# A change to a kernel

A Trainium2 kernel in raw Bass. Each change is traced through the code before it is run; then its result is given, and at the end why.

## The inputs

From the reference program:

~~~python
D_MODEL = 1024
BATCH = 1
SEQ = 256
DEPTH = 2
GRID_W = 64
CTX_LEN = 256
HEAD_DIM = 64
N_Q_HEADS = 12
N_KV_HEADS = 4
Q_PER_KV = N_Q_HEADS // N_KV_HEADS
ATTN_WIDTH = N_Q_HEADS * HEAD_DIM
KV_WIDTH = N_KV_HEADS * HEAD_DIM
N_FOURIER_GROUPS = 4
FOURIER_GROUP_DIM = 64
FOURIER_WIDTH = N_FOURIER_GROUPS * FOURIER_GROUP_DIM
MIX_WIDTH = ATTN_WIDTH + FOURIER_WIDTH
EVEN_IN_WIDTH = ATTN_WIDTH + 2 * KV_WIDTH + FOURIER_WIDTH
EVEN_SPLITS = (ATTN_WIDTH, ATTN_WIDTH + KV_WIDTH, ATTN_WIDTH + 2 * KV_WIDTH)
CONV_WIDTH = D_MODEL
CONV_K = 3
D_FF = 2816
N_EXPERTS = 8
TOP_K = 2
D_EXPERT = 3584
Q_BLOCK = 128
ROPE_THETA = 10000.0
ROPE_AXIS_DIM = HEAD_DIM // 2
NORM_EPS = 1e-6
N_EVEN = (DEPTH + 1) // 2
N_ODD = DEPTH // 2
kernel_name = 'hybrid_fourier_gqa_shortconv_moe_dit'
_drawn_inputs = setup_inputs
def setup_inputs(seed: int = 0) -> dict:
    key = jax.random.key(seed)
    ks = jax.random.split(key, 21)
    D = D_MODEL
    f32 = jnp.float32
    return {
        'x': jax.random.normal(ks[0], (BATCH, SEQ, D), f32),
        'c': jax.random.normal(ks[1], (BATCH, D), f32),
        'ctx': jax.random.normal(ks[2], (BATCH, CTX_LEN, D), f32),
        'c_ctx': jax.random.normal(ks[3], (D,), f32),
        'ada_w': _normal(ks[4], (DEPTH, D, 6 * D), D),
        'ada_b': 0.02 * jax.random.normal(ks[5], (DEPTH, 6 * D), f32),
        'norm_w': 1.0 + 0.05 * jax.random.normal(ks[6], (DEPTH, 4, D), f32),
        'e_w_in': _normal(ks[7], (N_EVEN, D, EVEN_IN_WIDTH), D),
        'e_q_gain': 1.0 + 0.05 * jax.random.normal(ks[8], (N_EVEN, HEAD_DIM), f32),
        'e_k_gain': 1.0 + 0.05 * jax.random.normal(ks[9], (N_EVEN, HEAD_DIM), f32),
        'e_w_out': _normal(ks[10], (N_EVEN, MIX_WIDTH, D), MIX_WIDTH),
        'e_ffn_gate': _normal(ks[11], (N_EVEN, D, D_FF), D),
        'e_ffn_up': _normal(ks[12], (N_EVEN, D, D_FF), D),
        'e_ffn_down': _normal(ks[13], (N_EVEN, D_FF, D), D_FF),
        'o_w_in': _normal(ks[14], (N_ODD, D, 3 * CONV_WIDTH), D),
        'o_conv_w': _normal(ks[15], (N_ODD, CONV_K, CONV_WIDTH), CONV_K),
        'o_w_out': _normal(ks[16], (N_ODD, CONV_WIDTH, D), CONV_WIDTH),
        'o_router': _normal(ks[17], (N_ODD, D, N_EXPERTS), D),
        'o_exp_gate': _normal(ks[18], (N_ODD, N_EXPERTS, D, D_EXPERT), D),
        'o_exp_up': _normal(ks[19], (N_ODD, N_EXPERTS, D, D_EXPERT), D),
        'o_exp_down': _normal(ks[20], (N_ODD, N_EXPERTS, D_EXPERT, D), D_EXPERT),
    }
def setup_inputs(seed=0):
    import zlib
    import numpy as np
    out = dict(_drawn_inputs(seed))
    spreads = {}
    factors = {'e_q_gain': 3.7, 'e_k_gain': 2.891}
    for name, (base, spread) in spreads.items():
        noise = np.random.default_rng([zlib.crc32(name.encode()), seed]).standard_normal(out[name].shape)
        drawn = base * np.exp(spread * noise) if base else spread * noise
        out[name] = jnp.asarray(drawn.astype(out[name].dtype))
    for name, factor in factors.items():
        out[name] = (out[name] * factor).astype(out[name].dtype)
    return out
~~~

## The kernel

This version passes the check below. Parts that the changes do not touch are left out, as marked.

~~~python
from contextlib import ExitStack
import numpy as np
import concourse.bass as bass
from concourse import mybir
P = 128
D = 1024
KD = D // P
SEQ = 256
TB = SEQ // P
CTX = 256
NKB = (SEQ + CTX) // P
HD = 64
NQ, NKV = 12, 4
PAIRS = NQ // 2
AW, KW, FW = NQ * HD, NKV * HD, 256
FG = 64
GRID_W = 64
D_FF = 2816
NF = D_FF // P
E = 8
DE = 3584
NFE = DE // P
EPS = 1e-6
SCALE = HD ** -0.5
RING = 7
UNIT = 4096
BANK = 512
PART = 256
WIDTHS = (64, 96, 128, 144, 160, 192, 256)
WIDE = 2
ARMS = [("a", 64), ("a", 96), ("a", 144), ("b", 96), ("b", 64), ("a", 128), ("a", 160), ("a", 192), ("a", 256)]
FOLLOWS = {ARMS[i][::-1]: ARMS[i + 1] for i in range(len(ARMS) - 1) if ARMS[i][1] in (64, 96)}
COPY_FOR = {64: 128, 96: 64}
TURN_AFTER = 4
BLOCKS = {64: [(0, 64)], 96: [(0, 64), (64, 32)], 128: [(0, 128)], 144: [(0, 128), (128, 32)],
          160: [(0, 128), (128, 32)],
          192: [(0, 128), (128, 64)], 256: [(0, 128), (128, 128)]}
HEAD_ORDER = [h for g in range(2) for i in range(3) for h in (6 * g + i, 6 * g + 3 + i)]
F32 = mybir.dt.float32
I32 = mybir.dt.int32
ALU = mybir.AluOpType
ACT = mybir.ActivationFunctionType
AX = mybir.AxisListType.X
# ... lines 44 to 58 left out
ORDER = stream_order()
AT = {what: n for n, what in enumerate(ORDER)}
BASE = len(ORDER)
GU_UNITS = NFE // 2
PER_EXPERT = GU_UNITS + NFE // 4
UNITS = BASE + E * PER_EXPERT
assert len(WIDTHS) <= 8
HALF = UNIT // 2
HALVES = 2 * PER_EXPERT
HOME = [0, 1, 2, 3, 4, 5, 6, 7, 8, 9, 10, 11, 12, 13, 14, 15,
        0, 1, 2, 3, 6, 7, 8, 9, 10, 11, 12, 13, 14, 15, 4, 5,
        6, 7, 8, 9, 10, 11, 12, 13, 14, 15]
HOMES = max(HOME) + 1
STAYS = [HOME.count(h) for h in range(HOMES)]
STAY = [HOME[:p].count(HOME[p]) for p in range(HALVES)]
LAST_HOME = HOME[HALVES - 1]
BY_HALVES = [u for u in range(PER_EXPERT) if HOME[2 * u] >= 2 * RING or u in (2 * RING // 2 + 1, PER_EXPERT - 2)]
def signals(p):
    return p % 2 == 0 or p // 2 in BY_HALVES
LANDS = [sum(HOME[p] == h and signals(p) for p in range(HALVES)) for h in range(HOMES)]
LAND = [sum(HOME[q] == HOME[p] and signals(q) for q in range(p)) for p in range(HALVES)]
RETURNED = 96
assert len(HOME) == HALVES and HOME[:2 * RING] == list(range(2 * RING))
def ring_slot(home):
    return (BASE + home // 2) % RING
def base_units(s):
    return (BASE - s + RING - 1) // RING
V_C, V_B0, V_G, V_CONV, V_ROUTER, V_END = 0, 16, 32, 64, 88, 152
C_ID, C_ONE, C_REV, C_PICK, C_ROWS, C_POW, C_EXP, C_TOK, C_END = 0, 128, 256, 264, 266, 270, 278, 286, 288
EMPTY = 65536.0
LAYOUTS = [(0, 64), (0, 128), (64, 32), (128, 32), (128, 64), (128, 128)]
def build(nc, stream, x_in, ctx_in, vecs, consts, rope, dft, gains, ada_b, norm_w, late, out):
    ctx = ExitStack()
    with ctx:
        def sb(name, shape, dt=F32):
            return ctx.enter_context(nc.sbuf_tensor(name, shape, dt))
        def sem(name):
            return ctx.enter_context(nc.semaphore(name))
# ... lines 97 to 116 left out
        rows_store = nc.dram_tensor("rows_store", (SEQ, D), F32).ap()
        y_store = nc.dram_tensor("y_store", (SEQ * E, D), F32).ap()
        slot_table = nc.dram_tensor("slot_table", (SEQ * E, 2), F32).ap()
        ps = ctx.enter_context(nc.psum_tensor("ps", [P, 8, BANK], F32))
# ... lines 121 to 167 left out
        before, beats = acc[:, 5632:5760], acc[:, 5760:5888]
# ... lines 169 to 174 left out
        def small(a, n, w):
            return acc[:, 4200 + a:4200 + a + 2 * n].rearrange("p (b e) -> p b e", b=TB)[:, :, 0:w]
# ... lines 177 to 198 left out
        red_ps, red_ok, rows_ok, ada_acc = sem("red_ps"), sem("red_ok"), sem("rows_ok"), sem("ada_acc")
        gu_ps, silu_out, a_ok = sem("gu_ps"), sem("silu_out"), sem("a_ok")
        c_out, z_ok, conv_ps = sem("c_out"), sem("z_ok"), sem("conv_ps")
# ... lines 202 to 216 left out
        def slot(what):
            return ring[:, AT[what] % RING, :]
        def wait_landed(eng, what):
            n = AT[what]
            eng.wait_ge(landed[n % RING], 16 * (n // RING + 1))
        def used_up(ins, what):
            ins.then_inc(used[AT[what] % RING], 1)
        def home_at(home):
            if home >= 2 * RING:
                at = (0, 5 * D)[home - 2 * RING]
                return wide_acc[:, at:at + HALF]
            return ring[:, ring_slot(home), home % 2 * HALF:(home % 2 + 1) * HALF]
        def home_landed(home):
            if home >= 2 * RING:
                return landed_more[home - 2 * RING]
            return (landed_odd if home % 2 else landed)[ring_slot(home)]
        def landed_earlier(home):
            return 0 if home >= 2 * RING or home % 2 else 16 * base_units(ring_slot(home))
        def result(width, b):
            if WIDTHS.index(width) < WIDE:
                return y_slot[:, 0, b * BANK:(b + 1) * BANK]
            return y_slot[:, b, :]
        def pre_stat(norm, b):
            c = 4 * (TB * norm + b)
            return stat[:, c:c + 1], stat[:, c + 1:c + 2], stat[:, c + 2:c + 3]
        def post_stat(norm, b):
            c = 40 + 3 * (TB * norm + b)
            return stat[:, c:c + 1], stat[:, c + 1:c + 2], stat[:, c + 2:c + 3]
        def part_stat(kind, post, b):
            c = 64 + 2 * (6 * kind + TB * post + b)
            return stat[:, c:c + 1], stat[:, c + 1:c + 2]
        HEADS = [4, 4, 4, 4, 8, 8, 4, 4]
# ... lines 249 to 251 left out
        def hcols(i, blk):
            c = sum(HEADS[:blk])
            return hstat[:, i, c:c + HEADS[blk]]
        def y_bank(post, b):
            bank = 2 * b + (4 if post < 3 else 0)
            return ps[:, bank:bank + 2, :]
        def half_order(post, b):
            return (1, 0) if (post, b) == (1, 1) else (0, 1)
        def down_tiles(d):
            n = min(4, NF - 4 * d) // 2
            return slice(4 * d, 4 * d + n), slice(4 * d + n, 4 * d + 2 * n), n
        def down_weights(d):
            w = slot(("down", d)).rearrange("p (k n) -> p k n", k=4)
            n = down_tiles(d)[2]
            return w[:, 0:n, 0:BANK], w[:, 0:n, BANK:D], w[:, n:2 * n, 0:BANK], w[:, n:2 * n, BANK:D]
        def down_tokens(d):
            k1, k2, n = down_tiles(d)
            return kDown[:, k1, 0:P], kDown[:, k2, 0:P], kDown[:, k1, P:SEQ], kDown[:, k2, P:SEQ]
        S1, T1, S2, T2, S4, S3, T3, T4 = range(1, 9)
        DOWNS = -(-NF // 4)
        def sums_at(d, which):
            return 8 * d + which
# ... lines 274 to 279 left out
            def load(n, s):
                sp.dma_start(ring[:, s, :], stream[n, :, :]).then_inc(landed[s], 16)
# ... lines 282 to 293 left out
            def load_part(e, p):
                if p // 2 not in BY_HALVES:
                    if p % 2:
                        sp.dma_start(ring[:, ring_slot(HOME[p]), :], stream[BASE + e * PER_EXPERT + p // 2, :, :],
                                     ).then_inc(landed[ring_slot(HOME[p])], 16)
                    return
                sp.dma_start(home_at(HOME[p]),
                             stream[BASE + e * PER_EXPERT + p // 2, :, p % 2 * HALF:(p % 2 + 1) * HALF],
                             ).then_inc(home_landed(HOME[p]), 16)
# ... lines 303 to 332 left out
        def _(pool):
# ... lines 334 to 382 left out
            def load_list(o):
                s0, n = LAYOUTS[o]
                for r in range(P // n):
                    pool.dma_start(slot_list[n * r:n * (r + 1), o * E:(o + 1) * E, :].rearrange("p e w -> p (e w)"),
                                   by_slot[s0:s0 + n, :]).then_inc(lists_in, 16)
# ... lines 388 to 395 left out
            def fetch_rows(e):
                if e == 1:
                    pool.wait_ge(rows_free, 1)
                pool.wait_ge(gather_ps, 4 * e)
                for b in range(TB):
                    pool.indirect_dma_start(
                        out=xn[:, b, :], out_offset=None, in_=rows_store,
                        in_offset=bass.IndirectOffsetOnAxis(ap=token_at[:, b, e:e + 1], axis=0),
                        bounds_check=SEQ - 1, oob_is_err=False).then_inc(rows_back, 16)
# ... lines 405 to 409 left out
            def fetch_results(dst, j, back):
                for b in range(TB):
                    pool.indirect_dma_start(
                        out=dst[:, b, :], out_offset=None, in_=y_store,
                        in_offset=bass.IndirectOffsetOnAxis(ap=row_at[:, 2 * b + j:2 * b + j + 1], axis=0),
                    ).then_inc(back, 16)
# ... lines 416 to 421 left out
        def _(act):
            links = [0]
            def link(ins):
                links[0] += 1
                ins.then_inc(achain, 1)
                act.wait_ge(achain, links[0])
            def rms(src, junk, st, n):
                link(act.activation(junk, src, ACT.Square, accum_out=st[0]))
                act.activation(st[1], st[0], ACT.Sqrt, bias=eps[:, 0:1], scale=1.0 / n).then_inc(root, 1)
# ... lines 431 to 441 left out
            def take_mod(n):
                act.wait_ge(mod_rows, n + 1)
                act.activation(mod_part[:, n, :], ps[:, 4 + n % 2, :], ACT.Copy).then_inc(mod_part_ok, 1)
            def shift_scale_ctx(h):
                act.wait_ge(mod_ok, h + 1)
                for k in range(KD // 2 * h, KD // 2 * (h + 1)):
                    act.activation(hTc[:, k, :], hTc[:, k, :], ACT.Identity, bias=ab[:, 1, 1, k:k + 1],
                                   scale=ab[:, 1, 0, k:k + 1]).then_inc(hT_act, 1)
# ... lines 450 to 459 left out
            def take_queries(j):
                act.activation(qT[:, 2 * j:2 * j + 2, :].rearrange("p k t -> p (k t)"), ps[:, 4 + j, :],
                               ACT.Copy).then_inc(qT_ok, 1)
# ... lines 463 to 505 left out
            def rms_y(post, b):
                st, part = post_stat(post, b), part_stat(0, post, b)
                h0, h1 = half_order(post, b)
                act.wait_ge(y_ps, 2 * (TB * post + b) + 1)
                act.activation(red_rows if (post, b) == (1, 0) else junk[:, b, 0:BANK], y_bank(post, b)[:, h0, :], ACT.Square, accum_out=part[0]).then_inc(y_sq, 1)
                act.wait_ge(y_sq, 2 * (TB * post + b) + 1)
                act.activation(part[1], part[0], ACT.Identity, bias=eps[:, 0:1], scale=1.0 / D)
                act.wait_ge(y_ps, 2 * (TB * post + b) + 2)
                act.activation(junk[:, b, BANK:D], y_bank(post, b)[:, h1, :], ACT.Square, accum_out=st[0]).then_inc(y_sq, 1)
                act.wait_ge(y_sq, 2 * (TB * post + b) + 2)
                act.activation(st[1], st[0], ACT.Sqrt, bias=part[1], scale=1.0 / D).then_inc(root, 1)
            def squares_x(post, pre, b):
                st, part = pre_stat(pre, b), part_stat(1, post, b)
                act.wait_ge(x_ok, 2 * (TB * post + b) + 1)
                link(act.activation(xn[:, b, 0:BANK], x[:, b, 0:BANK], ACT.Square, accum_out=part[0]))
                act.activation(part[1], part[0], ACT.Identity, bias=eps[:, 0:1], scale=1.0 / D)
                act.wait_ge(x_ok, 2 * (TB * post + b) + 2)
                links[0] += 1
                act.activation(xn[:, b, BANK:D], x[:, b, BANK:D], ACT.Square, accum_out=st[0]).then_inc(achain, 1)
            def root_x(post, pre, b):
                st, part = pre_stat(pre, b), part_stat(1, post, b)
                act.wait_ge(achain, links[0])
                act.activation(st[1], st[0], ACT.Sqrt, bias=part[1], scale=1.0 / D).then_inc(root, 1)
            def post_pre(post, pre):
                for b in range(TB):
                    rms_y(post, b)
                    squares_x(post, pre, b)
                    root_x(post, pre, b)
                    act.wait_ge(xT_ok, TB * pre + b + 1)
                    if pre == 2 and b == 0:
                        act.wait_ge(red_ok, 3)
                    for k in range(KD // 2):
                        act.activation(hT[:, k, b * P:(b + 1) * P], ps[:, 4 + 2 * b, k * P:(k + 1) * P],
                                       ACT.Identity, bias=ab[:, pre, 1, k:k + 1],
                                       scale=ab[:, pre, 0, k:k + 1]).then_inc(hT_act, 1)
            post_pre(0, 2)
            for j in range(NF):
# ... lines 543 to 547 left out
            for j in range(KD):
                act.wait_ge(conv_ps, j + 1)
                if j >= 2:
                    act.wait_ge(z_ok, j - 1)
                act.activation(conv_c[:, j % 2, :], ps[:, 2 * (j % 2), SEQ:2 * SEQ], ACT.Copy).then_inc(c_out, 1)
            for b in range(TB):
# ... lines 554 to 562 left out
            def take_gather(count):
                for k in range(KD // 2):
                    if k % 2 == 0:
                        act.wait_ge(gather_ps, count + k // 2 + 1)
                    act.activation(hTe[:, k, :], ps[:, k // 2, (k % 2) * SEQ:(k % 2 + 1) * SEQ], ACT.Identity,
                                   bias=ab[:, 4, 1, k:k + 1], scale=ab[:, 4, 0, k:k + 1]).then_inc(hTe_act, 1)
# ... lines 569 to 584 left out
                def take_turned(u):
                    act.wait_ge(eT_ps, e * GU_UNITS + u + 1)
                    act.activation(aT_e[:, u, :, :].rearrange("p b n -> p (b n)"), ps[:, 6 + u % 2, :],
                                   ACT.Copy).then_inc(eT_ok, 1)
                def silu_units(wide):
                    for u in range(GU_UNITS):
                        act.wait_ge(e_ps, e * GU_UNITS + u + 1)
                        q = 2 * (u % 2)
                        act.activation(gated_e[:, u % 2, :, :], ps[:, q:q + 2, 0:SEQ], ACT.Silu).then_inc(e_silu, 1)
                        if u and not wide:
                            take_turned(u - 1)
                    if wide:
                        act.sem_inc(eT_ok, GU_UNITS)
                    else:
                        take_turned(GU_UNITS - 1)
# ... lines 600 to 616 left out
                def store_blocks(width):
                    act.wait_ge(ye_act, e * 2 + 4)
                    act.wait_ge(ye_dve, e * 2 + 4)
                    count = 0
                    for b, (s0, n) in enumerate(BLOCKS[width]):
                        cols = D // (P // n)
                        for r in range(P // n):
                            act.dma_start(by_slot[s0:s0 + n, e, r * cols:(r + 1) * cols],
                                          result(width, b)[n * r:n * (r + 1), 0:cols]).then_inc(returned, 16)
                            count += 16
                    if count < RETURNED:
                        act.sem_inc(returned, RETURNED - count)
                def store_from(i):
                    blocks = BLOCKS[WIDTHS[i]]
                    later = [n for n in range(i + 1, len(WIDTHS)) if BLOCKS[WIDTHS[n]] != blocks]
                    if not later:
                        store_blocks(WIDTHS[i])
                        return
                    with act.If_lt(which, later[0]):
                        store_blocks(WIDTHS[i])
                    with act.Else():
                        store_from(later[0])
# ... lines 639 to 644 left out
        def _(dve):
            links = [0]
            def link(ins):
                links[0] += 1
                ins.then_inc(dchain, 1)
                dve.wait_ge(dchain, links[0])
# ... lines 651 to 653 left out
            def norm_rows(src, dst, st):
                roots[0] += 1
                dve.wait_ge(root, roots[0])
                link(dve.reciprocal(st[2], st[1]))
                dve.tensor_scalar(dst, src, st[2], None, ALU.mult).then_inc(xn_ok, 1)
            dve.wait_ge(x_in_s, 16)
            for b in range(TB):
                norm_rows(x[:, b, :], xn[:, b, :], pre_stat(0, b))
            dve.wait_ge(small_in, 32)
            def shift_scale(h):
                ks = slice(KD // 2 * h, KD // 2 * (h + 1))
                dve.wait_ge(mod_sums, h + 1)
                b0 = vec[:, V_B0:V_B0 + 16].rearrange("p (s k) -> p s k", s=2)[:, :, ks]
                link(dve.tensor_tensor(mods0[:, :, ks, :], ps[:, 6, 0:32].rearrange("p (s k v) -> p s k v", s=2, v=2)[:, :, ks, :],
                                       b0.unsqueeze(3).to_broadcast([P, 2, KD // 2, 2]), ALU.add))
                for v in range(2):
                    dve.tensor_copy(ab[:, v, 1, ks], mods0[:, 0, ks, v])
                    last = dve.scalar_tensor_tensor(out=ab[:, v, 0, ks], in0=mods0[:, 1, ks, v], scalar=1.0,
                                                    in1=vec[:, V_G + ks.start:V_G + ks.stop], op0=ALU.add, op1=ALU.mult)
                    if v == 0:
                        link(last)
                        dve.wait_ge(raw_act, 4)
                        for k in range(ks.start, ks.stop):
                            dve.tensor_scalar(hT[:, k, :], hT[:, k, :], ab[:, 0, 0, k:k + 1], ab[:, 0, 1, k:k + 1],
                                              ALU.mult, ALU.add).then_inc(hT_dve, 1)
# ... lines 679 to 747 left out
            for n in range(TB * NQ + 6):
# ... lines 749 to 758 left out
                if 0 <= m < TB * NQ:
                    dve.wait_ge(prob, m + 1)
                    link(dve.reciprocal(att[:, 2, m:m + 1], att[:, 1, m:m + 1]))
                    dve.tensor_scalar(probs[:, m % 4, :], probs[:, m % 4, :], att[:, 2, m:m + 1], None,
                                      ALU.mult).then_inc(norm_p, 1)
                m = n - 6
# ... lines 765 to 768 left out
            def gate_half(i, bank):
                half = gg[:, i // 2, (i % 2) * BANK:(i % 2 + 1) * BANK]
                dve.tensor_tensor(half, half, ps[:, bank, :], ALU.mult).then_inc(red_ok, 1)
            def rows_out(bank):
                dve.tensor_copy(red_rows, ps[:, bank, :]).then_inc(rows_ok, 1)
            def factors(pre, bank, g):
                def blocks(a):
                    return a.rearrange("p (r m) -> p r m", m=4)
                src = ps[:, bank, 0:16].rearrange("p (m r) -> p r m", r=4)
                dve.tensor_copy(blocks(ab[:, pre, 1, :]), src[:, 0:2, :])
                dve.scalar_tensor_tensor(out=blocks(ab[:, pre, 0, :]), in0=src[:, 2:4, :], scalar=1.0,
                                         in1=blocks(vec[:, V_G + KD * g:V_G + KD * (g + 1)]), op0=ALU.add,
                                         op1=ALU.mult).then_inc(red_ok, 1)
# ... lines 782 to 789 left out
            def attention_factors():
                dve.wait_ge(red_ps, 4)
                factors(2, 2, 1)
                dve.wait_ge(red_ok, 3)
            def add_y(post, b):
# ... lines 795 to 802 left out
                for h in range(2):
                    cols = slice(h * BANK, (h + 1) * BANK)
                    dve.scalar_tensor_tensor(out=x[:, b, cols], in0=xn[:, b, cols], scalar=st[2], in1=x[:, b, cols],
                                             op0=ALU.mult, op1=ALU.add).then_inc(x_ok, 1)
            def post_pre(post, pre, last_factors=None, between=None):
                for b in range(TB):
                    if b and between:
                        between()
                    add_y(post, b)
                    norm_rows(x[:, b, :], xn[:, b, :], pre_stat(pre, b))
                    if b == 0 and last_factors is not None:
                        last_factors()
                    dve.wait_ge(xT_ok, TB * pre + b + 1)
                    for k in range(KD // 2, KD):
                        dve.tensor_scalar(hT[:, k, b * P:(b + 1) * P], ps[:, 5 + 2 * b, (k % 4) * P:(k % 4 + 1) * P],
                                          ab[:, pre, 0, k:k + 1], ab[:, pre, 1, k:k + 1], ALU.mult,
                                          ALU.add).then_inc(hT_dve, 1)
            post_pre(0, 2, attention_factors)
# ... lines 821 to 863 left out
            def total(out, in_ps, other):
                return dve.tensor_tensor(out, in_ps, other, ALU.add)
# ... lines 866 to 877 left out
            def second_rows():
                dve.wait_ge(part, 5)
                dve.wait_ge(y_ps, 2 * (TB + 1))
                total(y_other, ps[:, 7, :], y_part).then_inc(u_ok, 1)
                dve.wait_ge(u_ok, 3)
                total(ps[:, 7, :], ps[:, 3, :], y_other).then_inc(y_ps, 1)
                dve.wait_ge(part, 6)
                total(ps[:, 6, :], ps[:, 6, :], y_other).then_inc(y_ps, 1)
            post_pre(1, 3, between=second_rows)
            link(dve.memset(conv_in, 0.0))
            for j in range(KD):
# ... lines 889 to 891 left out
                link(dve.tensor_scalar(conv_s[:, r, :], conv_in[:, r, 0:SEQ], vec[:, V_CONV + j:V_CONV + j + 1],
                                       None, ALU.mult))
                for t in (1, 2):
                    c = V_CONV + KD * t + j
# ... lines 896 to 898 left out
                dve.tensor_tensor(aT[:, j * SEQ:(j + 1) * SEQ], conv_s[:, r, :], ps[:, 2 * r, 0:SEQ],
                                  ALU.mult).then_inc(z_ok, 1)
                if 1 <= j < 7:
                    ada_unit(1, *units1[5 + j])
# ... lines 903 to 937 left out
            link(dve.tensor_reduce(rank, duel.rearrange("p b e h f -> p b e (h f)"), AX, ALU.add))
            dve.tensor_scalar(chosen, rank, 2.0, None, ALU.is_lt).then_inc(chosen_ok, 1)
            dve.tensor_scalar(first, rank, 0.0, None, ALU.is_equal)
            link(dve.tensor_scalar(second, rank, 1.0, None, ALU.is_equal))
            link(dve.tensor_tensor(rank, second, logit, ALU.mult))
            dve.tensor_reduce(rt[:, 1, :], rank, AX, ALU.add)
# ... lines 944 to 948 left out
            for b in range(TB):
                last = dve.tensor_scalar(sel[:, b, 0:P], iota1[:, 0:P], slot_of[:, b, 0:1], None, ALU.is_equal)
            last.then_inc(sel_ok, 1)
            for b in range(TB):
                last = dve.tensor_scalar(sel[:, b, P:SEQ], iota1[:, P:SEQ], slot_of[:, b, 0:1], None, ALU.is_equal)
            last.then_inc(sel_ok, 1)
            count = ps[0:1, 4, 0:E]
            wsum = hstat[0:1, 0, 0:E]
            link(dve.tensor_scalar(wsum, count, float(WIDTHS[0]), None, ALU.is_gt))
            for w in WIDTHS[1:-1]:
                link(dve.scalar_tensor_tensor(out=wsum, in0=count, scalar=float(w), in1=wsum, op0=ALU.is_gt, op1=ALU.add))
# ... lines 960 to 962 left out
            def take_gather(count):
                for k in range(KD // 2, KD):
                    if k % 2 == 0:
                        dve.wait_ge(gather_ps, count + k // 2 + 1)
                    dve.tensor_scalar(hTe[:, k, :], ps[:, k // 2, (k % 2) * SEQ:(k % 2 + 1) * SEQ],
                                      ab[:, 4, 0, k:k + 1], ab[:, 4, 1, k:k + 1], ALU.mult,
                                      ALU.add).then_inc(hTe_dve, 1)
# ... lines 970 to 974 left out
            dve.wait_ge(exp_out, 1)
            link(dve.tensor_scalar(rt[:, 5, :], rt[:, 4, :], 1.0, None, ALU.add))
            link(dve.reciprocal(rt[:, 6, :], rt[:, 5, :]))
            link(dve.tensor_tensor(rt[:, 7, :], rt[:, 4, :], rt[:, 6, :], ALU.mult))
# ... lines 979 to 996 left out
            def next_width():
                dve.reg_alu(widths, widths, 3, ALU.logical_shift_right)
# ... lines 999 to 1015 left out
            with dve.Fori(0, E) as e:
# ... lines 1017 to 1024 left out
                with dve.Else():
                    weigh()
                    dve.wait_ge(y_back, 16 * TB)
                    for b in range(TB):
                        last = dve.tensor_scalar(y_sum[:, b, :], y_sum[:, b, :], rt[:, 6, b:b + 1], None, ALU.mult)
                    link(last)
                    dve.wait_ge(y_more_back, 16 * TB)
# ... lines 1032 to 1043 left out
        def _(pe):
            def turn_rows(src, bank0, order):
                for b in range(TB):
                    pe.wait_ge(xn_ok, order * TB + b + 1)
                    for k in range(KD):
                        last = pe.transpose(ps[:, bank0 + k // 2, (k % 2) * SEQ + b * P:(k % 2) * SEQ + (b + 1) * P],
                                            src[:, b, k * P:(k + 1) * P], ident)
                    last.then_inc(xT_ok, 1)
            def stay_warm(n):
                for _ in range(n):
                    pe.transpose(ps[:, 7, 0:P], ident, ident)
# ... lines 1055 to 1058 left out
            def mod_products(n):
                what = ("mod", (0, 2, 1, 3)[n])
                wait_landed(pe, what)
                w = slot(what).rearrange("p (k n) -> p k n", k=KD)
                for half in range(2):
                    for r in range(4):
                        last = pe.matmul(ps[32 * r:32 * r + 2, 4 + n % 2, :], silu_c[:, 2 * r + half, :],
                                         w[:, 2 * r + half, :], start=(half == 0), stop=(half == 1))
                last.then_inc(mod_rows, 1)
            def mod_columns(n):
                pe.wait_ge(mod_part_ok, n + 1)
                j = (0, 2, 1, 3)[n]
                for m in range(4):
                    c = 2 * (4 * j + m)
                    last = pe.matmul(ps[:, 6, c:c + 2], mod_part[:, n, m * P:(m + 1) * P], pick,
                                     start=True, stop=True)
                    if m == 0:
                        used_up(last, ("mod", j))
                return last
            def project_in(blk, ks):
                unit = ("win", 0 if blk < 4 else 1 if blk < 6 else 2)
                lhs, lhs_ok = (hTc, hT_act) if blk in (2, 3) else (hT, hT_dve)
                b = blk % 2
                w = slot(unit).rearrange("p (k n) -> p k n", k=KD)
                for k in ks:
                    if blk in (0, 2):
                        pe.wait_ge(lhs_ok, k + 1)
                    last = pe.matmul(ps[:, blk, :], lhs[:, k, b * P:(b + 1) * P], w[:, k, :],
                                     start=(k == 0), stop=(k == KD - 1))
                    if k == 0 and blk in (4, 6):
# ... lines 1089 to 1117 left out
            def turn_queries(pairs):
                for i in pairs:
                    for b in range(TB):
                        last = pe.transpose(ps[:, 4 + i // 2, (i % 2) * SEQ + b * P:(i % 2) * SEQ + (b + 1) * P],
                                            q_tok[:, b, i * P:(i + 1) * P], ident)
                last.then_inc(qT_ps, 1)
# ... lines 1124 to 1137 left out
            def scores(n):
                i, b = n // 4, (n // 2) % 2
                for half in range(2):
                    keys = slice(half * SEQ, (half + 1) * SEQ)
                    for a in range(2):
                        rows = slice(a * HD, (a + 1) * HD)
                        last = pe.matmul(ps[:, (n + a) % 4, keys], qT[rows, i, b * P:(b + 1) * P], kT[rows, i // 3, keys],
                                         start=True, stop=True)
                        if half:
                            last.then_inc(score, 1)
# ... lines 1148 to 1187 left out
                        pe.wait_ge(qT_ok, 3)
                    if m == 3:
                        pe.wait_ge(f_ok, 1)
                    if m >= 5:
                        pe.wait_ge(o_ok, m // 2 - 1)
                    for kb in range(NKB):
                        for a in range(2):
                            kv = 2 * (i // 3) + a
                            last = pe.matmul(ps[a * HD:(a + 1) * HD, 6 + b, 0:P], v_tok[:, kb, kv * HD:(kv + 1) * HD],
                                             probsT[:, (m - 1 + a) % 4, kb * P:(kb + 1) * P],
                                             start=(kb == 0), stop=(kb == NKB - 1))
                    last.then_inc(pv, 1)
            pe.wait_ge(ada_acc, 2)
            pe.wait_ge(prob, TB * NQ)
            for i in range(2):
                pe.matmul(ps[:, i, :], ones, acc[:, i * BANK:(i + 1) * BANK], start=True, stop=True).then_inc(red_ps, 1)
            def sum_rows(c, bank, before=None):
                for r in range(4):
                    last = pe.matmul(ps[32 * r:32 * (r + 1), bank, :], ones[:, 0:32],
                                     acc[:, c + r * BANK:c + (r + 1) * BANK], start=True, stop=True)
                    if r == 0 and before:
                        used_up(last, before)
                last.then_inc(red_ps, 1)
            def columns(bank):
                for m in range(4):
                    last = pe.matmul(ps[:, bank, 4 * m:4 * m + 4], red_rows[:, m * P:(m + 1) * P], pick_rows,
                                     start=True, stop=True)
                last.then_inc(red_ps, 1)
            def turn(pre, b, before=None):
                if pre < 4:
                    pe.wait_ge(xn_ok, TB * pre + b + 1)
                else:
                    pe.wait_ge(x_ok, 2 * (TB * 2 + b) + 1)
                rows = xn if pre < 4 else x
                for k in range(KD):
                    if pre == 4 and k == KD // 2:
                        pe.wait_ge(x_ok, 2 * (TB * 2 + b) + 2)
                    last = pe.transpose(ps[:, 4 + 2 * b + k // 4, (k % 4) * P:(k % 4 + 1) * P],
                                        rows[:, b, k * P:(k + 1) * P], ident)
                    if k == 0 and before:
                        used_up(last, before)
                last.then_inc(xT_ok, 1)
            def wait_hT(pre, b, k):
                half = KD // 2
                pe.wait_ge(hT_act if k < half else hT_dve, KD + KD * (pre - 2) + half * b + k % half + 1)
            def project(units, per_unit, nblocks, lhs, pre, inserted, lhs_ok=None):
                for b in range(TB):
                    for k in range(nblocks):
                        unit = units[k // per_unit]
                        if b == 0 and k % per_unit == 0:
                            wait_landed(pe, unit)
                        w = slot(unit).rearrange("p (k n) -> p k n", k=per_unit)
                        if (b, k) in inserted:
                            inserted[b, k]()
                        if b == 0 and lhs_ok is not None:
                            pe.wait_ge(lhs_ok, k + 1)
                        for h in (0, 1) if k < nblocks - 4 else (0,):
                            last = pe.matmul(ps[:, 4 + 2 * b + h, :], lhs(k)[:, b * P:(b + 1) * P],
                                             w[:, k % per_unit, h * BANK:(h + 1) * BANK],
                                             start=(k == 0), stop=(k == nblocks - 1))
                        if b == TB - 1 and k % per_unit == per_unit - 1 and k < nblocks - 4:
                            used_up(last, unit)
                    last.then_inc(y_ps, 1)
                    for k in range(nblocks - 4, nblocks):
                        unit = units[k // per_unit]
                        w = slot(unit).rearrange("p (k n) -> p k n", k=per_unit)
                        if b == 1 and k == nblocks - 2:
                            turn(pre, 0)
                        last = pe.matmul(ps[:, 5 + 2 * b, :], lhs(k)[:, b * P:(b + 1) * P], w[:, k % per_unit, BANK:D],
                                         start=(k == 0), stop=(k == nblocks - 1))
                        if b == TB - 1 and k % per_unit == per_unit - 1 and k < nblocks - 1:
                            used_up(last, unit)
                    last.then_inc(y_ps, 1)
            pe.wait_ge(probT_ok, TB * NQ)
            pe.wait_ge(o_ok, TB * PAIRS)
            def sums_attention():
                pe.wait_ge(ada_acc, 6)
                sum_rows(D, 2)
            def columns_attention():
                pe.wait_ge(rows_ok, 1)
                columns(2)
            project([("wout", 0), ("wout", 1)], 4, KD, lambda k: mixT[:, k, :], 2, {(1, 1): sums_attention, (1, 3): columns_attention})
            pe.wait_ge(red_ok, 3)
            def gu_products(j, t0, t1, before=None):
                w = slot(("gu", j // 2)).rearrange("p (f g k n) -> p f g k n", f=2, g=2, k=KD)
                for g in range(2):
                    for k in range(KD):
                        last = pe.matmul(ps[:, j % 4, g * SEQ + t0:g * SEQ + t1], w[:, j % 2, g, k, :],
                                         hT[:, k, t0:t1], start=(k == 0), stop=(k == KD - 1))
                        if before and (g, k) == (0, 0):
                            used_up(last, before)
                return last
            wait_landed(pe, ("gu", 0))
            for k in range(KD):
                wait_hT(2, 0, k)
            for j in range(4):
                if j == 2:
                    wait_landed(pe, ("gu", 1))
                if j == 3:
                    turn(2, 1, ("wout", 1))
                gu_products(j, 0, P)
            for k in range(KD):
                wait_hT(2, 1, k)
            for j in range(4):
                gu_products(j, P, SEQ, ("gu", 0) if j == 2 else None).then_inc(gu_ps, 1)
            for j in range(4, NF):
                if j % 2 == 0:
                    wait_landed(pe, ("gu", j // 2))
                pe.wait_ge(a_ok, j - 3)
                gu_products(j, 0, SEQ, None if j % 2 else ("gu", j // 2 - 1)).then_inc(gu_ps, 1)
                if j == 5:
                    pe.wait_ge(ada_acc, 8)
# ... lines 1300 to 1305 left out
            def columns_ffn():
                pe.wait_ge(rows_ok, 2)
                pe.wait_ge(a_ok, NF)
                columns(0)
            def product(bank, lhs, w, d):
                n = down_tiles(d)[2]
                for k in range(n):
                    last = pe.matmul(ps[:, bank, :], lhs[:, k, :], w[:, k, :], start=(d == 0 and k == 0),
                                     stop=(d == DOWNS - 1 and k == n - 1))
                return last
            def raw(d):
                b11, _, b21, _ = down_weights(d)
                a11, a12, _, _ = down_tokens(d)
                wait_landed(pe, ("down", d))
                pe.wait_ge(a_ok, min(4 * d + 4, NF))
                one = product(6, a11, b11, d)
                two = product(4, a12, b21, d)
                if d == DOWNS - 1:
                    one.then_inc(part, 1)
                two.then_inc(raw_done, 1)
            def six(d):
                if d == 0:
                    pe.wait_ge(rows_ok, 2)
                pe.wait_ge(sums, sums_at(d, T2))
                return product(7, token_sums[d % 2][:, 1], weight_sums[d % 2][1], d)
            def five(d):
                if d == 0:
                    pe.wait_ge(a_ok, NF)
                return product(3, token_sums[d % 2][:, 0], weight_sums[d % 2][0], d)
            def three(d):
                pe.wait_ge(sums, sums_at(d, S4))
                return product(5, token_sums[d % 2][:, 2], down_weights(d)[3], d)
            def mix(d):
                six(d)
                five(d)
                three(d).then_inc(mixed, 1)
            def seven(d):
                pe.wait_ge(sums, sums_at(d, T3))
                return product(7, down_tokens(d)[2], down_weights(d)[1], d)
            def four(d):
                pe.wait_ge(sums, sums_at(d, T4))
                return product(6, down_tokens(d)[3], down_weights(d)[2], d)
# ... lines 1348 to 1371 left out
            def conv_products(i, t0, t1):
                j, part = i // 3, i % 3
                w = slot(("owin", i // 4)).rearrange("p (f k n) -> p f k n", f=4, k=KD)
                bank, c = (2 * (j % 2) + 1, 0) if part == 2 else (2 * (j % 2), part * SEQ)
                for k in range(KD):
                    last = pe.matmul(ps[:, bank, c + t0:c + t1], w[:, i % 4, k, :], hT[:, k, t0:t1],
                                     start=(k == 0), stop=(k == KD - 1))
                    if k == 0 and i % 4 == 0 and i >= 8:
                        used_up(last, ("owin", i // 4 - 1))
                return last
            wait_landed(pe, ("owin", 0))
            for k in range(KD):
                wait_hT(3, 0, k)
            for i in range(6):
                if i == 3:
                    turn(3, 1, ("down", -(-NF // 4) - 1))
                if i == 4:
                    wait_landed(pe, ("owin", 1))
                conv_products(i, 0, P)
            for k in range(KD):
                wait_hT(3, 1, k)
            for i in range(3 * KD):
                j = i // 3
                if i % 4 == 0 and i >= 8:
                    wait_landed(pe, ("owin", i // 4))
                if i % 3 == 0 and j >= 2:
                    pe.wait_ge(z_ok, j - 1)
                last = conv_products(i, P if i < 6 else 0, SEQ)
                if i % 3 == 2:
                    last.then_inc(conv_ps, 1)
                elif i == 3:
                    used_up(last, ("owin", 0))
            pe.wait_ge(ada_acc, 8 + 12)
            sum_rows(3 * D, 7, ("owin", 5))
            def gates_conv():
                pe.wait_ge(z_ok, KD)
                for i in range(4):
                    c = (5 if i >= 2 else 2) * D + (i % 2) * BANK
                    pe.matmul(ps[:, i, :], ones, acc[:, c:c + BANK], start=True, stop=True).then_inc(red_ps, 1)
            def columns_conv():
                pe.wait_ge(rows_ok, 3)
                pe.wait_ge(red_ok, 10)
                columns(0)
            def shift_of_router():
                pe.wait_ge(router_ok, 1)
                pe.matmul(ps[:, 1, 0:E], ones, shift_sum, start=True, stop=True).then_inc(shift_ps, 1)
            project([("owout", 0), ("owout", 1)], 4, KD, lambda k: aT[:, k * SEQ:(k + 1) * SEQ], 4,
                    {(0, KD - 2): gates_conv, (1, 0): columns_conv, (1, KD - 3): shift_of_router}, z_ok)
            pe.wait_ge(red_ok, 11)
            def stay_warm(n):
                for _ in range(n):
                    pe.transpose(ps[:, 2, 0:P], ident, ident)
            for b in range(TB):
                if b == 1:
                    pe.addr_align(256, offset=0, max_nops=0)
                    stay_warm(6)
                    turn(4, 1)
                    stay_warm(5)
                for k in range(KD):
                    wait_hT(4, b, k)
                    last = pe.matmul(ps[:, 3 * b, 0:E], hT[:, k, b * P:(b + 1) * P], router_s[:, k, :],
                                     start=(k == 0), stop=(k == KD - 1))
                    if (b, k) == (0, 0):
                        used_up(last, ("owout", 1))
                last.then_inc(logit_ps, 1)
            stay_warm(12)
            pe.wait_ge(chosen_ok, 1)
            pe.wait_ge(late_in, 32)
            pe.matmul(ps[:, 1, 0:E], before, chosen[:, 0, :], start=True, stop=True)
            pe.matmul(ps[:, 1, E:2 * E], before, chosen[:, 1, :], start=True, stop=False)
            pe.matmul(ps[:, 1, E:2 * E], ones, chosen[:, 0, :], start=False, stop=True)
            pe.matmul(ps[0:1, 4, 0:E], ones[:, 0:1], chosen[:, 0, :], start=True, stop=False)
            pe.matmul(ps[0:1, 4, 0:E], ones[:, 0:1], chosen[:, 1, :], start=False, stop=True).then_inc(rank_ps, 1)
            def gather(slots):
                for j in range(4):
                    for i in range(2):
                        for b in range(TB):
                            last = pe.matmul(ps[:, j, i * SEQ + slots.start:i * SEQ + slots.stop],
                                             xn[:, b, (2 * j + i) * P:(2 * j + i + 1) * P],
                                             sel[:, b, slots], start=(b == 0), stop=(b == TB - 1))
                    if slots.start == 0:
                        last.then_inc(gather_ps, 1)
                return last
            def turn_expert(e):
                pe.wait_ge(rows_back, e * 32 + 32)
                pe.wait_ge(e_a, e * GU_UNITS + GU_UNITS)
                for j in range(4):
                    for i in range(2):
                        for b in range(TB):
                            last = pe.transpose(ps[:, j, i * SEQ + b * P:i * SEQ + (b + 1) * P],
                                                xn[:, b, (2 * j + i) * P:(2 * j + i + 1) * P], ident)
                    last.then_inc(gather_ps, 1)
            def landed_of(e, i, h=0):
                p = 2 * i + h
                home = HOME[p]
                if signals(p):
                    pe.wait_ge(home_landed(home), e * (16 * LANDS[home]) + landed_earlier(home) + 16 * (LAND[p] + 1))
            def half_at(i, h):
                return home_at(HOME[2 * i + h])
            def half_done(ins, i, h):
                ins.then_inc(given_back[HOME[2 * i + h]], 1)
# ... lines 1473 to 1478 left out
            def next_width():
                pe.reg_alu(which, widths, 7, ALU.bitwise_and)
                pe.reg_alu(pair, widths, 63, ALU.bitwise_and)
                pe.reg_alu(widths, widths, 3, ALU.logical_shift_right)
# ... lines 1483 to 1497 left out
            def is_wide(width):
                return WIDTHS.index(width) >= WIDE
            def wide_steps(width):
                return [(b, g, k) for b in range(2) for g in range(2) for k in range(KD)] if is_wide(width) else []
            def done_before(width, u):
                if not is_wide(width) and any(n == 32 for _, n in BLOCKS[width]):
                    return [] if u % 2 else [u - 2, u - 1] if u else []
                return [u - 1] if u else []
            def turn(e, width, u, tile):
                pe.wait_ge(e_a, e * GU_UNITS + u + 1)
                if u >= 2:
                    pe.wait_ge(eT_ok, e * GU_UNITS + u - 1)
                for b, (s0, n) in enumerate(BLOCKS[width]):
                    if n == 32 and u % 2 == 0:
                        continue
                    for c in range(0, P, tile):
                        last = pe.matmul(ps[c:c + tile, 6 + u % 2, b * 256:b * 256 + P],
                                         aT_e[:, u, b, c:c + tile], ident, start=True, stop=True)
                last.then_inc(eT_ps, 1)
            def gate_up(e, width):
                for u in range(GU_UNITS):
# ... lines 1519 to 1536 left out
                    for b, (s0, n) in enumerate([] if is_wide(width) else BLOCKS[width]):
                        tiles = P // n
                        if tiles == 4 and u % 2 == 0:
                            continue
                        bank = 2 * (u % 2) + b
                        finished = ([] if b < len(BLOCKS[width]) - 1 else [u - 1, u] if tiles == 4 else [u])
# ... lines 1543 to 1669 left out
            for copy, width in ARMS:
# ... lines 1671 to 1674 left out
                with nc.body(f"arm{width}{copy}", parent=program, valid_engines=on_pe):
# ... lines 1676 to 1683 left out
                    enter_arm(f"after{width}{copy}", FOLLOWS.get((width, copy)), f"last{width}{copy}",
                              (lambda: combine(width)) if width == 64 else (lambda: pe.br(f"last{width}")))
            for width in WIDTHS[1:]:
                with nc.body(f"last{width}", parent=program, valid_engines=on_pe):
# ... lines 1688 to 1692 left out
def kernel(**inputs):
# ... lines 1694 to 1703 left out
    def rows(w, j):
        return w[4 * j * P:4 * (j + 1) * P].reshape(-1, P, D).transpose(1, 0, 2).reshape(P, -1)
    def gate_up(g, u, j):
        gu = np.stack([g[:, 2 * j * P:2 * (j + 1) * P], u[:, 2 * j * P:2 * (j + 1) * P]])
        return gu.reshape(2, KD, P, 2, P)
# ... lines 1709 to 1737 left out
    def by_channel(v):
        return np.moveaxis(v.reshape(*v.shape[:-1], KD, P), -1, 0)
# ... lines 1740 to 1746 left out
    consts = np.concatenate([np.eye(P), np.ones((P, P)), np.tile(E - np.arange(E), (P, 1)),
                             np.arange(P)[:, None] % 32 == np.arange(2),
                             np.arange(P)[:, None] == 32 * np.arange(4),
                             np.tile(8.0 ** np.arange(E), (P, 1)), np.tile(np.arange(E) - E, (P, 1)),
                             np.arange(P)[:, None] + P * np.arange(TB)], axis=1).astype(f32)
    above = np.stack([np.tril(np.ones((E, E)), -1), np.triu(np.ones((E, E)), 1)], axis=1).reshape(1, -1)
    late = np.concatenate([np.tile(np.arange(SEQ + 1), (P, 1)), np.triu(np.ones((P, P)), 1),
                           np.tile(above, (P, 1))], axis=1).astype(f32)
    pos = np.arange(SEQ)
    freq = (10000.0 ** (-np.arange(16, dtype=f32) / f32(16))).astype(f32)
    ang = np.stack([(pos // GRID_W).astype(f32)[:, None] * freq, (pos % GRID_W).astype(f32)[:, None] * freq], axis=1)
    cos, sin = np.cos(ang.astype(np.float64)), np.sin(ang.astype(np.float64))
    rope = np.stack([np.stack([cos, cos], axis=2), np.stack([-sin, sin], axis=2)]).reshape(2, TB, P, HD)
# ... lines 1760 to 1766 left out
    swap = np.arange(HD).reshape(2, 2, 16)[:, ::-1].reshape(-1)
    gains = np.concatenate([a["e_q_gain"][0], a["e_q_gain"][0][swap], a["e_k_gain"][0], a["e_k_gain"][0][swap]])[None]
    arrays = {
        "stream": stream, "x_in": a["x"][0], "ctx_in": a["ctx"][0], "vecs": vecs, "consts": consts,
# ... lines 1771 to 1775 left out
    args = [nc.dram_tensor(k, v.shape, F32, kind="ExternalInput").ap() for k, v in arrays.items()]
    out = nc.dram_tensor("out", (SEQ, D), F32, kind="ExternalOutput").ap()
# ... lines 1778 to 1781 left out
~~~

## The check

Each version is built for the chip and then run in the instruction-level simulator with its race detector on. The run must end, and the outputs must be finite and agree with the reference within bounds. A version can fail by a data race, a semaphore race, a deadlock, NaN or inf, wrong values, a read of memory that it has not written, or a refusal by the build. The simulator fills memory that was never written with NaN and refuses most reads of bytes that still belong to an earlier tile.

## Change 1, to the kernel above

~~~diff
--- before.py
+++ after.py
@@ -1230,9 +1230,11 @@
             def wait_hT(pre, b, k):
                 half = KD // 2
                 pe.wait_ge(hT_act if k < half else hT_dve, KD + KD * (pre - 2) + half * b + k % half + 1)
-            def project(units, per_unit, nblocks, lhs, pre, inserted, lhs_ok=None):
-                for b in range(TB):
-                    for k in range(nblocks):
+            def project(units, per_unit, nblocks, lhs, pre, inserted, lhs_ok=None, both_rows=0):
+                for b, ks in ([(0, range(both_rows)), (1, range(both_rows)), (0, range(both_rows, nblocks)),
+                               (1, range(both_rows, nblocks))] if both_rows else
+                              [(0, range(nblocks)), (1, range(nblocks))]):
+                    for k in ks:
                         unit = units[k // per_unit]
                         if b == 0 and k % per_unit == 0:
                             wait_landed(pe, unit)
@@ -1247,6 +1249,8 @@
                                              start=(k == 0), stop=(k == nblocks - 1))
                         if b == TB - 1 and k % per_unit == per_unit - 1 and k < nblocks - 4:
                             used_up(last, unit)
+                    if ks[-1] < nblocks - 1:
+                        continue
                     last.then_inc(y_ps, 1)
                     for k in range(nblocks - 4, nblocks):
                         unit = units[k // per_unit]
@@ -1416,7 +1420,7 @@
                 pe.wait_ge(router_ok, 1)
                 pe.matmul(ps[:, 1, 0:E], ones, shift_sum, start=True, stop=True).then_inc(shift_ps, 1)
             project([("owout", 0), ("owout", 1)], 4, KD, lambda k: aT[:, k * SEQ:(k + 1) * SEQ], 4,
-                    {(0, KD - 2): gates_conv, (1, 0): columns_conv, (1, KD - 3): shift_of_router}, z_ok)
+                    {(1, 0): lambda: pe.wait_ge(rows_ok, 3), (1, 1): gates_conv, (0, KD - 4): columns_conv, (1, KD - 2): shift_of_router}, z_ok, KD // 2)
             pe.wait_ge(red_ok, 11)
             def stay_warm(n):
                 for _ in range(n):
~~~

### Trace

1. The hunks.
- Hunk 1: `project` gains `both_rows`; the pass order becomes (0, k0–3), (1, k0–3), (0, k4–7), (1, k4–7). Banks 4–7, ring units, `landed`, `used`, `z_ok`.
- Hunk 2: `continue` skips the `y_ps` increments and the second-half loop when `ks[-1] < nblocks - 1`.
- Hunk 3: the `owout` call passes `both_rows = 4`. Inserts move: `rows_ok >= 3` at (1,0), `gates_conv` at (1,1), `columns_conv` at (0,4), `shift_of_router` at (1,6). Banks 0–3, 7; `red_ps`, `red_ok`, `router_ok`.

2. The `wout` call has `both_rows=0`: passes are `range(8)`, `ks[-1] = 7`, and 7 < 7 is false. Its instruction stream is unchanged.

3. The `owout` call by hand, `nblocks - 4 = 4`.
- (0, k0–3): both halves into banks 4, 5, `start` at k=0; `continue`.
- (1, k0–3): banks 6, 7, `start` at k=0; `continue`.
- (0, k4–7): h=0 into bank 4, `stop` at 7, `y_ps`+1; the second loop adds k4–7 into bank 5, `y_ps`+1.
- (1, k4–7): bank 6, `y_ps`+1; bank 7 with `turn(4, 0)` at k=6, `y_ps`+1.
Each bank gets eight products, and `y_ps` rises four times in the old order.

4. Four groups are now open together: does one `start` clear another's bits? The Trainium skill, "PSUM — Partial Sum Buffer", states that a first matmul clears bits only in its own bank. The inserted `start=True` matmuls hit banks 0–3 (`gates_conv`), 0 (`columns(0)`) and 1 (shift). None touches 4–7, so the partial sums survive.

5. Is `aT` written before each read? `pe.wait_ge(lhs_ok, k + 1)` runs for b=0 only. Pass (1, k0–3) reads column blocks 0–3, and `z_ok >= 4` was passed at (0,3); each `z_ok` increment covers a full `j * SEQ:(j + 1) * SEQ` block, both b. Later passes follow `z_ok >= 8`. Covered.

6. Weights. `wait_landed` fires at (0,0) for `owout 0` and at (0,4) for `owout 1`; passes with k<4 read unit 0 only. `used_up(last, unit)` fires at b=1, k=3, now earlier. Does anything read `owout 0` afterwards? All later products have `k // 4 = 1`. The same PSUM page states that matmuls start and complete in program order, so the increment on the (1,3) matmul covers the earlier readers. That matmul carries only this increment, since `continue` skips `y_ps`. `owout 1` is still released at the router's first matmul.

7. Bank 7 is the sharpest move. `sum_rows(3 * D, 7, ...)` writes it just before `project`, and `rows_out(bank)` reads it with `.then_inc(rows_ok, 1)`. The b=1 products now overwrite it four k-steps after. The insert runs before the matmuls of its step (`inserted[b, k]()` precedes the `for h` loop), so `pe.wait_ge(rows_ok, 3)` at (1,0) orders the write after the copy. Bank 6 last held `turn(3, 1)` output, whose readers were awaited through `wait_hT(3, 1, k)` for all k.

8. Banks 0–3. `gates_conv` keeps its own `pe.wait_ge(z_ok, KD)` before overwriting the convolution banks. `columns_conv` keeps `rows_ok >= 3` and `red_ok >= 10` before writing bank 0, so `gate_half` has finished reading. `shift_of_router` writes bank 1 after that same `red_ok` wait and its `router_ok` wait. The logit matmuls into bank 0 stay behind `pe.wait_ge(red_ok, 11)`.

9. Increment order. `red_ps` still rises as `sum_rows`, four gates, `columns`; each count names the same producer as before. `rows_ok >= 3` is awaited twice at one value, which is harmless.

10. Can a wait cycle form? Two PE waits moved ahead of PE increments.
- `rows_ok >= 3` now precedes `gates_conv`. The copy needs only the `sum_rows` increment, issued before `project`. A cycle would need the DVE to run `gate_half` before `rows_out(7)`.
- `red_ok >= 10` now precedes the b=0 `y_ps` increments. A cycle would need the DVE to wait for `y_ps` of post 2 before the fourth `gate_half`.
The DVE calls lie in lines 903–937, which are left out; the printed lines show no such order. `router_ok` at (1,6) comes after `columns(0)` and both b=0 `y_ps` increments, as it did at (1,5), so everything it could depend on from PE has been issued.

11. `turn(4, 0)` overwrites banks 4, 5 at the old place, behind `x_ok`. ACT and DVE read banks 4, 5 while PE writes 6, 7 and 1: different banks. No new allocation or operand form appears.

12. Weighing. No printed line gives a fault. The riskiest new access is the early b=1 write into bank 7, closed by `pe.wait_ge(rows_ok, 3)` at (1,0). The remaining risk is a deadlock through the unprinted DVE order of step 10. The forecast is a pass.

Verdict before the run: it passes the check (chance of passing: 77 in 100).

### Result

The version passed the check. It also gave the right result on a Trainium2 chip.

## Why change 1 passed

A near version failed with a data race:

~~~text
PsumBankConflict: PSUM bank conflict (core 0): DVE READ(ps) and the earlier PE WRITE(ps) both use PSUM bank 7, partitions 0-31, and nothing orders them: the earlier instruction is PE instruction #1283 and engine DVE is only synchronized with PE instructions through #1273.
Prior Instruction I-4101 :  PE Matmult out=[dt.float32@ps_set+3584:[[4096, 128], [1, 512]]] in=[dt.float32@ring_set+12800:[[28672, 128], [1, 512]], dt.float32@aT_set+128:[[7168, 128], [1, 128]]] start_tensor_calc=True stop_tensor_calc=False tile_size=(128, 128) tile_position=(0, 0) 
[cut]
~~~

From that version to this one:

~~~diff
--- before.py
+++ after.py
@@ -1421,5 +1421,5 @@
                 pe.matmul(ps[:, 1, 0:E], ones, shift_sum, start=True, stop=True).then_inc(shift_ps, 1)
             project([("owout", 0), ("owout", 1)], 4, KD, lambda k: aT[:, k * SEQ:(k + 1) * SEQ], 4,
-                    {(1, 1): gates_conv, (0, KD - 4): columns_conv, (1, KD - 2): shift_of_router}, z_ok, KD // 2)
+                    {(1, 0): lambda: pe.wait_ge(rows_ok, 3), (1, 1): gates_conv, (0, KD - 4): columns_conv, (1, KD - 2): shift_of_router}, z_ok, KD // 2)
             pe.wait_ge(red_ok, 11)
             def stay_warm(n):
~~~

The risk is PSUM bank 7. `sum_rows(3 * D, 7, ("owin", 5))` fills it just before `project`, and the DVE copies it out, likely in `rows_out`, which increments `rows_ok`; the call itself is not printed. In the original kernel, `columns_conv` stood at `(1, 0)`, so its `pe.wait_ge(rows_ok, 3)` came before the first b=1 product. The change moves it to `(0, KD - 4)`, which now runs after pass (1, k0–3). The added `(1, 0): lambda: pe.wait_ge(rows_ok, 3)` restores the order, because `inserted[b, k]()` precedes that step's matmuls.

The near version lacks this entry. Its message names I-4101: `ps_set+3584` is 7 × 512, `aT_set+128` is k=0 and b=1, and `start_tensor_calc=True`, so it is the h=1 matmul of (1,0). The DVE is synchronized only through #1273. Eight b=0 matmuls and two more lead to #1283, so #1273 is likely the last `sum_rows` matmul.

The rule comes from the message and agrees with the Trainium skill, "PSUM — Partial Sum Buffer": two engines that use one bank and quadrant at once collide, giving an error and wrong data, so a semaphore must order them. The near version on a chip: not run.

The trace in hindsight. The forecast was right. Step 7 decided it: it named the early b=1 write into bank 7 and the wait at (1,0), the entry whose absence made the near version fail. 

At least three steps rested on left-out DVE lines: step 8, which took `red_ok >= 10` to mean that `gate_half` had finished; step 10, which took the copy to need only the `sum_rows` increment and guessed where the DVE calls lie; and step 7, which took the third `rows_ok` increment to come from the bank 7 copy. The pass settles the deadlock doubt of step 10, and the two runs together support the reading of step 7.

To carry over. When a matmul loop is reordered and an inserted helper moves, list the waits inside that helper and check which PSUM writes they also guarded by position. Each bank's first write in the new order must be ordered after the other engines' earlier accesses, reads and writes, to the same bank and quadrant, as the wait at (1,0) does here for bank 7.
